# A change to a kernel

A Trainium2 kernel in raw Bass. Each change is traced through the code before it is run; then its result is given, and at the end why.

## The inputs

From the reference program:

~~~python
D_MODEL = 2048
BATCH = 1
SEQ = 256
DEPTH = 1
N_META = 16
CONV_CH = D_MODEL
CONV_WIDTH = 31
GLA_HEADS = 4
GLA_DK = D_MODEL // 2 // GLA_HEADS
GLA_DV = D_MODEL // GLA_HEADS
GLA_GATE_RANK = 16
GLA_TAU = 16.0
GLA_CHUNK = 64
PEER_HEADS = 8
PEER_NKEYS = 128
PEER_N = PEER_NKEYS * PEER_NKEYS
PEER_DK = 256
PEER_TOPK = 16
PEER_TOKEN_BLOCK = 128
EPS = 1e-6
COL_CONV = 2 * CONV_CH
COL_Q = GLA_HEADS * GLA_DK
COL_K = GLA_HEADS * GLA_DK
COL_V = GLA_HEADS * GLA_DV
COL_R = GLA_HEADS * GLA_DV
COL_A = GLA_GATE_RANK
COL_MERGE = 2 * D_MODEL
COL_TOTAL = COL_CONV + COL_Q + COL_K + COL_V + COL_R + COL_A + COL_MERGE
N_MEM = 256
N_MIXERS = 2
EXPAND = 2
INNER = EXPAND * D_MODEL
XA_HEADS = 4
XA_WIDTH = INNER // 4
XA_DIM = XA_WIDTH // XA_HEADS
MIX_WIDTH = INNER - XA_WIDTH
DN_HEAD_DIM = 128
DN_V_HEADS = MIX_WIDTH // DN_HEAD_DIM
DN_QK_HEADS = DN_V_HEADS // 2
DN_QK_WIDTH = DN_QK_HEADS * DN_HEAD_DIM
DN_CONV = 4
DN_CHUNK = 64
SB_HEAD_DIM = 128
SB_BLOCK = 128
def setup_inputs(seed=0):
    out = dict(first_inputs(seed))
    for name, value in second_inputs(seed + 1).items():
        if name != "x":
            out[name + "_2"] = value
    return out
def setup_inputs(seed=0):
    import zlib
    import numpy as np
    out = dict(_drawn_inputs(seed))
    spreads = {}
    factors = {'conv_ln_g': 2.966,
     'conv_ln_b': 3.087,
     'gla_norm_g': 3.449,
     'norm_g_2': 3.802,
     'mem_norm_g_2': 8.0,
     'xa_q_norm_g_2': 8.0,
     'xa_k_norm_g_2': 8.0,
     'dn_out_norm_g_2': 6.136}
    for name, (base, spread) in spreads.items():
        noise = np.random.default_rng([zlib.crc32(name.encode()), seed]).standard_normal(out[name].shape)
        drawn = base * np.exp(spread * noise) if base else spread * noise
        out[name] = __import__('jax').numpy.asarray(drawn.astype(out[name].dtype))
    for name, factor in factors.items():
        out[name] = (out[name] * factor).astype(out[name].dtype)
    return out
~~~

## The kernel

This version passes the check below. Parts that the changes do not touch are left out, as marked.

~~~python
import itertools
import math
from contextlib import ExitStack, contextmanager
import concourse.bass as bass
from concourse import mybir
F32 = mybir.dt.float32
U32 = mybir.dt.uint32
ALU = mybir.AluOpType
ACT = mybir.ActivationFunctionType
AX = mybir.AxisListType
ds = bass.ds
P = 128
D = 2048
KT = D // P
TX = 256
NM = 16
T = NM + TX
MT = TX // P
# ... lines 19 to 28 left out
C_Q = 2 * D
# ... lines 30 to 37 left out
GSUB = 16
PH, NKEY, PTOP = 8, 128, 16
CD = 1280
DH = 128
VH = 24
KH = 12
# ... lines 44 to 49 stand in the diff
DCONV = 4
PAR = {}
_at = 0
# ... lines 53 to 61 left out
def build(nc, a, out):
# ... lines 63 to 81 left out
    MEM = 35584
    with outer:
        def tensor(name, shape, dt=F32):
            return outer.enter_context(nc.sbuf_tensor(name, shape, dt))
        PS = outer.enter_context(nc.psum_tensor("PS", [P, BANKS, BANK], F32))
        ring = tensor("ring", [P, RING, KT, PW])
        ident = tensor("ident", [P, P])
# ... lines 89 to 96 left out
        mem = tensor("mem", [P, MEM])
# ... lines 98 to 119 left out
        def spot(at, *shape):
            return shaped(mem[:, at:at + math.prod(shape)], shape)
# ... lines 122 to 124 left out
        NT, NSUB = 2 * GH, GC // GSUB
# ... lines 126 to 140 left out
        rT, bT, S = spot(16896, KT, TX), spot(20992, NT, T), spot(23168, NT, GDV)
# ... lines 142 to 147 left out
        sums, ls, sqb = spot(20152, 2, TX), spot(23168, NT, T), spot(23168, KT, TX)
# ... lines 149 to 167 left out
        with phase() as c:
# ... lines 169 to 181 left out
            with nc.Block() as block:
# ... lines 183 to 202 left out
                def _(pool):
# ... lines 204 to 218 left out
                    for k in range(KT):
# ... lines 220 to 222 left out
                        else:
                            pool.wait_ge(lsum, k)
                            nc.gpsimd.tensor_tensor(sums[:, 0, :], sums[:, 0, :], conv_y[:, k, :], ALU.add).then_inc(lsum, 1)
                    pool.wait_ge(squared, 1)
                    for k in range(1, KT):
                        if k > 1:
                            pool.wait_ge(qsum, k - 1)
                        nc.gpsimd.tensor_tensor(sums[:, 1, :], sqb[:, 0, :] if k == 1 else sums[:, 1, :], sqb[:, k, :],
                                                ALU.add).then_inc(qsum, 1)
# ... lines 232 to 425 left out
                def _(act):
# ... lines 427 to 480 left out
                    for m, rows in enumerate((P, P, NM)):
                        nc.scalar.activation(ss[0:rows, 1, m:m + 1], ss[0:rows, 0, m:m + 1], ACT.Sqrt,
                                             bias=eps_c[0:rows, :], scale=1.0 / D).then_inc(rt_done, 1)
# ... lines 484 to 495 left out
                    for half in range(2):
                        evict_to(34 + 2 * half)
                        tb, col, _ = PAR["b_alpha"]
                        for t in range(4 * half, 4 * half + 4):
                            act.wait_ge(z_ready, t + 1)
                            nc.scalar.activation(bT[:, t, :], PS[:, t % 4, 0:T], ACT.Identity,
                                                 bias=par[:, tb, col + t:col + t + 1]).then_inc(z_out, 1)
# ... lines 503 to 555 left out
                def _(dve):
# ... lines 557 to 580 left out
                    def chunk_diffs(n):
# ... lines 582 to 587 left out
                        for sub in range(NSUB):
                            w = (sub + 1) * GSUB
                            r = ref[:, :, sub:sub + 1]
                            for half in range(2):
                                tt = slice(NT // 2 * half, NT // 2 * (half + 1))
                                nc.vector.tensor_tensor(ks(half, sub), r[:, tt, :].broadcast_to([P, NT // 2, w]), b[:, tt, 0:w],
                                                        ALU.subtract).then_inc(diffs, 1)
                            ins = nc.vector.tensor_tensor(qs[:, :, sub * GSUB:w], b[:, :, sub * GSUB:w],
                                                          r.broadcast_to([P, NT, GSUB]), ALU.subtract)
                        ins.then_inc(diffs, 1)
                    def ks_mul(n, half):
                        k0 = NM + n * GC
                        for sub in range(NSUB):
                            w = (sub + 1) * GSUB
                            x = ks(half, sub)
                            ins = nc.vector.tensor_tensor(x, x, kq[:, NT // 2 * half:NT // 2 * (half + 1), k0:k0 + w], ALU.mult)
                        ins.then_inc(muls, 1)
# ... lines 605 to 624 left out
                    def state(n, half):
                        dve.wait_ge(s_done, 2 * n + half + 1)
                        for t in range(4 * half, 4 * half + 4):
                            if n == 0:
                                ins = nc.vector.tensor_copy(S[:, t, :], PS[:, t % 4, :])
                            else:
                                ins = nc.vector.scalar_tensor_tensor(S[:, t, :], S[:, t, :], dec[:, t, :], PS[:, t % 4, :],
                                                                     ALU.mult, ALU.add)
                        ins.then_inc(s_out, 1)
# ... lines 634 to 664 left out
                    tb, col, _ = PAR["conv_b"]
                    for g in range(KT // 2):
                        dve.wait_ge(glu, 2 * g + 2)
                        for tap in range(CONV_W):
                            for j in (2 * g, 2 * g + 1):
                                src = hp[:, j % 4, tap:tap + TX]
                                w = cw[:, tap * KT + j:tap * KT + j + 1]
                                if tap == 0:
                                    ins = nc.vector.tensor_scalar(acc[:, j % 4, :], src, w, par[:, tb, col + j:col + j + 1],
                                                                  ALU.mult, ALU.add)
                                else:
                                    dve.wait_ge(taps_done, done - 1)
                                    dst = acc[:, j % 4, :] if tap < CONV_W - 1 else conv_y[:, j, :]
                                    ins = nc.vector.scalar_tensor_tensor(dst, src, w, acc[:, j % 4, :], ALU.mult, ALU.add)
                                ins.then_inc(taps_done, 1)
# ... lines 680 to 684 left out
                    nc.vector.scalar_tensor_tensor(bT, bT, 0.0, ls, ALU.min, ALU.subtract).then_inc(zchain, 1)
                    dve.wait_ge(zchain, 1)
                    for t in range(NT):
                        nc.vector.tensor_tensor_scan(bT[:, t, :], keep, bT[:, t, :], 0.0, ALU.mult, ALU.add).then_inc(zchain, 1)
                    dve.wait_ge(zchain, 1 + NT)
                    nc.vector.tensor_tensor(kdm, bT[:, :, NM - 1:NM].broadcast_to([P, NT, NM]), bT[:, :, 0:NM],
                                            ALU.subtract).then_inc(diffs, 1)
                    nc.vector.tensor_tensor(kd, bT[:, :, NM + GC - 1:NM + GC].broadcast_to([P, NT, GC]), bT[:, :, NM:NM + GC],
                                            ALU.subtract).then_inc(diffs, 1)
                    chunk_diffs(0)
                    dve.wait_ge(mean_done, 1)
                    nc.vector.tensor_scalar(mu, PS[:, 0, 0:TX], 1.0 / D, None, ALU.mult).then_inc(mu_ready, 1)
                    dve.wait_ge(mu_ready, 1)
                    nc.vector.tensor_tensor(conv_y, conv_y, mu.unsqueeze(1).broadcast_to([P, KT, TX]), ALU.subtract).then_inc(centred, 1)
# ... lines 699 to 756 left out
        hT, x1 = xnT, h_tok
        _o = [20736]
        def piece(*shape):
            _o[0] += math.prod(shape)
            return spot(_o[0] - math.prod(shape), *shape)
# ... lines 762 to 771 left out
        LOWEST = -3.0e38
        LINKS = 20
        WS = 5
# ... lines 775 to 781 stand in the diff
        with phase() as c:
            (x_in, g_in, k_in, m_in, f_in, kt_tr, kt_out, h_added, h_squares, ht_done, ht_out, m_squares, m_roots,
             m_scale, m_scaled, mt_done, mt_out, h_sum, h_roots, h_scale, xn_done, q_out, sc_done, sc_out, chain, max_ready,
# ... lines 785 to 797 left out
            with nc.Block() as block:
                @block.sync
                def _(sp):
# ... lines 801 to 808 left out
                    for i in range(NKEY):
# ... lines 810 to 812 left out
                        if i == 80:
                            sp.wait_ge(vd_used, 32)
                            sp.dma_start(frow, a["normf_g"].unsqueeze(0).broadcast_to([P, D])).then_inc(f_in, 16)
                            sp.dma_start(wab, a["dn_ab"]).then_inc(ab_in, 16)
# ... lines 817 to 820 left out
                def _(pool):
# ... lines 822 to 826 left out
                    nc.gpsimd.dma_start(grow, a["norm2_g"][0:1, :].broadcast_to([P, D])).then_inc(g_in, 16)
                    for n in range(HN):
                        pool.wait_ge(found, n + 1)
                        for j in range(PTOP):
# ... lines 831 to 834 left out
                            nc.gpsimd.indirect_dma_start(
                                Ug[:, at % US, :], None, a["peer_u"][0],
                                bass.IndirectOffsetOnAxis(ap=idx[:, n, j:j + 1], axis=0)).then_inc(u_in[at % US], 16)
                    pool.wait_ge(exp_ready, HN)
                    for n in range(HN):
                        for j in range(PTOP):
# ... lines 841 to 844 left out
                            nc.gpsimd.indirect_dma_start(
                                Vg[:, at % GS, :], None, a["peer_vg"],
                                bass.IndirectOffsetOnAxis(ap=idx[:, n, j:j + 1], axis=0)).then_inc(vg_in[at % GS], 16)
# ... lines 848 to 851 left out
                def _(pe):
# ... lines 853 to 955 left out
                    def pick_transposes(m):
# ... lines 957 to 964 left out
                        nc.tensor.transpose(PS[:, 5, 2 * P:3 * P], wall[:, m, :], ident[:, :]).then_inc(it_done, 1)
# ... lines 966 to 1008 left out
                def _(act):
# ... lines 1010 to 1115 left out
                    for m in range(MT):
# ... lines 1117 to 1121 left out
                        nc.scalar.activation(ssf[:, 2, m:m + 1], ssf[:, 0, m:m + 1], ACT.Sqrt, bias=eps_c[:, :], scale=1.0 / D).then_inc(f_roots, 1)
# ... lines 1123 to 1125 left out
                        nc.scalar.activation(ssf[:, 4, m:m + 1], ssf[:, 1, m:m + 1], ACT.Sqrt, bias=eps_c[:, :], scale=1.0 / D).then_inc(f_roots, 1)
# ... lines 1127 to 1132 left out
                def _(dve):
                    dve.wait_ge(x_in, 32)
                    for p in range(2 * RING):
# ... lines 1136 to 1138 left out
                        for m in range(MT):
                            dve.wait_ge(tile_ready, TPI + TPP * G_WO + MT * p + m + 1)
                            hc = h_tok[:, m, p * PW:(p + 1) * PW]
                            nc.vector.tensor_tensor(hc, hc, PS[:, (MT * p + m) % 4, 0:PW], ALU.add).then_inc(h_added, 1)
                    dve.wait_ge(h_squares, 4 * RING)
                    nc.vector.tensor_reduce(rs2[:, 0, :], ssp, axis=AX.X, op=ALU.add).then_inc(h_sum, 1)
# ... lines 1145 to 1151 left out
                    def search(n):
# ... lines 1153 to 1155 left out
                        def then(ins):
                            at[0] += 1
                            ins.then_inc(chain, 1)
# ... lines 1159 to 1206 left out
                        nc.vector.scalar_tensor_tensor(idx[:, n, :], picked[:, 0, :], float(NKEY), picked[:, 1, :],
                                                       ALU.mult, ALU.add).then_inc(found, 1)
# ... lines 1209 to 1229 left out
                    for n in range(HN):
                        runs = beside.get(n, ())
                        steps = itertools.chain.from_iterable(search(later) for later in runs)
                        for j in range(PTOP):
                            at = n * PTOP + j
                            dve.wait_ge(u_in[at % US], 16 * (at // US + 1))
                            nc.vector.tensor_tensor_reduce(out=Ug[:, at % US, :], in0=Ug[:, at % US, :],
                                                           in1=xn_tok[:, n // PH, :], scale=1.0, scalar=0.0, op0=ALU.mult,
                                                           op1=ALU.add, accum_out=dots[:, n % 2, j:j + 1]).then_inc(u_used, 1)
# ... lines 1239 to 1250 left out
                    for n in range(HN):
                        m, h = divmod(n, PH)
                        for j in range(PTOP):
# ... lines 1254 to 1258 left out
                            nc.vector.scalar_tensor_tensor(hc, Vg[:, at % GS, :], wall[:, m, h * PTOP + j:h * PTOP + j + 1], hc,
                                                           ALU.mult, ALU.add).then_inc(vg_used, 1)
                    dve.wait_ge(y_dense, 1)
                    dve.wait_ge(f_in, 16)
                    def add_dense(m):
                        hc = h_tok[:, m, 0:2 * BANK]
                        nc.vector.tensor_tensor(hc, hc, PS[:, 2 * m:2 * m + 2, :].rearrange("p b n -> p (b n)"),
                                                ALU.add).then_inc(y_added, 1)
                        hc, w = h_tok[:, m, 2 * BANK:CD], CD - 2 * BANK
                        nc.vector.tensor_tensor(hc, hc, PS[:, 4 + m, 0:w], ALU.add).then_inc(y_added, 1)
# ... lines 1269 to 1293 left out
                    for k in range(3, KT, 4):
                        dve.wait_ge(nt_done, k // 2 + 1)
                        for j in (k - 1, k):
                            nc.vector.tensor_scalar(hT[:, j, :], PS[:, j // 2, (j % 2) * TX:(j % 2 + 1) * TX], pcol("norm_g_2", j), None,
# ... lines 1298 to 1304 stand in the diff
        kx_f, vx_f = flat(kx), flat(vx)
        rest = flat(xT)[:, KT * TX:KT * T]
        VG, QG, LEV = 4, 2, 7
        NG = VH // VG
        NCOL = 3 * MT * VH
        col = rest[:, 0:NCOL].rearrange("p (a m h) -> p a m h", a=3, m=MT)
# ... lines 1311 to 1317 stand in the diff
        def z_of(t0, n):
            return [("z", 56 + t, 24 + t) for t in range(t0, t0 + n)]
        tiles = [("x", 48 + t, 48 + t) for t in range(8)]
# ... lines 1321 to 1334 left out
        before = [{kind: sum(1 for x in tiles[:n] if x[0] == kind) for kind in "xcz"} for n in range(NTILE + 1)]
# ... lines 1336 to 1362 left out
        Y, YT, NT_, dT = (quad(o_f, n) for n in range(4))
        att, Pb, u = (quad(mix_f, n) for n in range(3))
        kq = mix_f[:, 3072:4096].rearrange("p (t n) -> p t n", n=TX)
        No, vt = dT, Pb
# ... lines 1367 to 1370 left out
        kt = x_f[:, 2560:2816].rearrange("p (h n) -> p h n", n=P)
        lev = x_f[:, 2816:2816 + LEV * P].rearrange("p (l n) -> p l n", n=P)
        mneg = x_f[:, 2816 + LEV * P:2816 + (LEV + 1) * P]
# ... lines 1374 to 1380 stand in the diff
        rto = kx_f[:, 1024:2048].rearrange("p (t n) -> p t n", n=TX)
        gsel = vx_f[0:VH, 0:1024].rearrange("p (h n) -> p h n", n=TX)
        SC, XS = DH ** -0.5, XD ** -0.5
        norm_jobs = [(kx[:, :, :], 2, 1.0 / XD, "xa_k_norm_g_2"), (A2[:, 48:56, :], 2, 1.0 / XD, "xa_q_norm_g_2")]
        norm_jobs += [(A2[:, 8 * n:8 * n + 8, :], 1, 1.0, None) for n in range(3)]
        def q4(bank):
            return PS[:, bank, :].rearrange("p (h n) -> p h n", n=P)
        def cast4(x):
            return x.broadcast_to([P, VG, P])
        def colg(which, m, i):
            return col[:, which, m, VG * i:VG * (i + 1)].unsqueeze(2)
        def pair(x):
# ... lines 1393 to 1398 stand in the diff
             p_ready, pt_done, pt_out, xo_done, xo_out, copied, sel_ready, rows_done, kqk_done, d_ready, dec_ready,
             qx_ready, n_ready, no_ready, p_done, p_out, y_done, y_out, tr_done, vt_out, u_done, u_out, st_done, s1_out,
             r_ready, ks_done, o_done, o_out, kd_ready, fixed, o_squares, o_summed, o_roots, o_inverse, o_normed,
             o2_taken, stored) = (sem("s2_" + n) for n in (
                "hlog_in", "ab_done", "ab_out", "tile_done", "conv_chain", "silu_done",
# ... lines 1404 to 1410 left out
            with nc.Block() as block:
                @block.sync
                def _(sp):
                    sp.dma_start(hlog[:, 0:1], a["dn_a_log_2"].rearrange("o h -> h o")).then_inc(hin, 16)
                    sp.dma_start(hlog[:, 1:2], a["dn_dt_bias_2"].rearrange("o h -> h o")).then_inc(hin, 16)
# ... lines 1416 to 1441 left out
                def _(pool):
                    at = [0]
                    def link(ins):
                        at[0] += 1
                        ins.then_inc(mchain, 1)
# ... lines 1447 to 1464 left out
                    for i in range(NG):
                        for l in range(LEV):
                            for m in range(MT):
# ... lines 1468 to 1473 left out
                                nc.gpsimd.tensor_tensor(No[:, m, :, :], NT_[:, m, :, :],
                                                        lev[:, l:l + 1, :].broadcast_to([P, VG, P]), ALU.mult).then_inc(no_ready, 1)
                @block.tensor
                def _(pe):
                    at = [0, 0]
                    def fill(name):
                        assert plan[at[0]][0] == name, (plan[at[0]], name)
                        at[0] += 1
                        while at[1] < upto[at[0] - 1]:
# ... lines 1483 to 1493 left out
                            ins = nc.tensor.matmul(bank_of(n), wts[:, n % WS, k, :], hT[:, k, :], start=(k == 0),
                                                   stop=(k == KT - 1))
                            if k == KT - 1:
                                ins.then_inc(tile_done, 1)
# ... lines 1498 to 1508 left out
                    def out_sums(i):
                        pe.wait_ge(o_squares, i + 1)
                        for g in range(VG):
                            last = nc.tensor.matmul(PS[:, 4 + g // 2, (g % 2) * TX:(g % 2 + 1) * TX], ones[:, :],
# ... lines 1513 to 1522 stand in the diff
                    pe.wait_ge(ab_out, 1)
                    pe.wait_ge(gchain, 1)
                    pe.wait_ge(bchain, 6)
# ... lines 1526 to 1532 stand in the diff
                    fill("n1")
                    for h in range(XH):
                        if h == 0:
                            pe.wait_ge(normed, 16)
                        else:
                            pe.wait_ge(xo_out, h)
                        for m in range(MT):
                            for d in range(2):
                                last = nc.tensor.matmul(PS[:, 4, m * TX:(m + 1) * TX],
                                                        A2[:, 48 + 2 * h + d, m * P:(m + 1) * P], kx[:, 2 * h + d, :],
                                                        start=(d == 0), stop=(d == 1))
                        last.then_inc(s_done, 1)
                        fill(f"s{h}")
                        if h == 2:
                            norm_sums(2)
                        if h == 0:
                            pe.wait_ge(tout, 1)
                        else:
                            pe.wait_ge(pt_out, h)
                        pe.wait_ge(p_ready, MT * (h + 1))
                        for m in range(MT):
                            for j in range(MT):
                                last = nc.tensor.transpose(PS[:, 5, j * TX + m * P:j * TX + (m + 1) * P],
                                                           xs[:, MT * h + m, j * P:(j + 1) * P], ident[:, :])
# ... lines 1557 to 1571 left out
                    for i in range(NG):
# ... lines 1573 to 1592 left out
                        for l in range(LEV):
                            for m in range(MT):
# ... lines 1595 to 1600 left out
                                for h in range(VG):
                                    rhs = ident[:, :] if l == 0 else Y[:, m, h, :]
# ... lines 1603 to 1606 left out
                            if l:
                                if l == 1 and i:
                                    pe.wait_ge(o_roots, i)
# ... lines 1610 to 1621 stand in the diff
                        for m in range(MT):
                            for h in range(VG):
                                last = nc.tensor.transpose(PS[:, m, h * P:(h + 1) * P], vg[:, h, m * P:(m + 1) * P],
                                                           ident[:, :])
                            if m == 0:
                                for w in range(QG):
                                    last = nc.tensor.transpose(PS[:, 2, w * P:(w + 1) * P], kq[:, w, 0:P], ident[:, :])
# ... lines 1629 to 1632 left out
                        for h in range(VG):
                            last = nc.tensor.matmul(PS[:, 4, h * P:(h + 1) * P], YT[:, 0, h, :], vt[:, 0, h, :],
# ... lines 1635 to 1691 left out
                def _(act):
                    at = [0]
                    def drain(name):
                        for n in range(at[0], finished_before(name)):
                            kind, _, dst = tiles[n]
                            had = before[n][kind]
                            if kind == "x":
                                act.wait_ge(tile_done, n // 2 * 2 + 2)
                                nc.scalar.activation(A2[:, dst, :], bank_of(n), ACT.Copy).then_inc(xq_taken, 1)
                            elif kind == "c":
                                act.wait_ge(conv_chain, DCONV * (had + 1))
                                nc.scalar.activation(A2[:, dst, :], dacc[:, had % 4, :], ACT.Silu).then_inc(silu_done, 1)
# ... lines 1704 to 1713 left out
                    def norm_roots(n):
# ... lines 1715 to 1719 left out
                        nc.scalar.activation(rtj[:, 0:w, :], PS[:, 0:w // 2, :].rearrange("p b (t n) -> p (b t) n", n=TX),
                                             ACT.Sqrt, bias=eps_c[:, :], scale=scale).then_inc(roots, 1)
                    def out_squares(i):
# ... lines 1723 to 1727 left out
                        nc.scalar.activation(sqo[:, :, :], A2[:, 24 + VG * i:24 + VG * (i + 1), :], ACT.Square).then_inc(o_squares, 1)
                    def out_roots(i):
                        act.wait_ge(o_summed, i + 1)
                        if i:
                            act.wait_ge(o_normed, VG * i)
                        nc.scalar.activation(rto[:, :, :], PS[:, 4:6, :].rearrange("p b (t n) -> p (b t) n", n=TX), ACT.Sqrt,
# ... lines 1734 to 1753 stand in the diff
                        "p (a m h) -> p a m h", a=2, m=MT), ACT.Copy).then_inc(tout, 1)
                    act.wait_ge(tout, 1)
                    nc.scalar.activation(col[:, 2, :, :], col[:, 0, :, :], ACT.Exp).then_inc(tout, 1)
                    act.wait_ge(xq_taken, 8)
                    norm_squares(1)
                    norm_roots(1)
                    drain("n1")
                    for h in range(XH):
                        for m in range(MT):
                            n = MT * h + m
                            act.wait_ge(mx, 2 * MT * (h + 1))
                            nc.scalar.activation(xs[:, n, :], PS[:, 4, m * TX:(m + 1) * TX], ACT.Exp,
                                                 bias=red[:, 1, n:n + 1], scale=XS, accum_out=red[:, 2, n:n + 1]).then_inc(e_done, 1)
                        drain(f"s{h}")
                        act.wait_ge(pt_done, h + 1)
                        nc.scalar.activation(pT[:, MT * h:MT * (h + 1), :], PS[:, 5, :].rearrange("p (j n) -> p j n", n=TX),
                                             ACT.Copy).then_inc(pt_out, 1)
                        drain(f"t{h}")
                        act.wait_ge(xo_done, h + 1)
                        nc.scalar.activation(A2[:, 48 + 2 * h:50 + 2 * h, :], PS[:, 4, :].rearrange("p (d n) -> p d n", n=TX),
                                             ACT.Copy).then_inc(xo_out, 1)
# ... lines 1775 to 1793 left out
                    for i in range(NG):
# ... lines 1795 to 1802 left out
                        nc.scalar.activation(kq[:, 0:QG, :], A2[:, 4 * i + QG:4 * i + 2 * QG, :], ACT.Copy).then_inc(copied, 1)
                        nc.scalar.activation(kq[:, QG:2 * QG, :], A2[:, 4 * i:4 * i + QG, :], ACT.Copy).then_inc(copied, 1)
                        act.wait_ge(silu_done, 24 + VG * (i + 1))
                        nc.scalar.activation(vg[:, :, :], A2[:, 24 + VG * i:24 + VG * (i + 1), :], ACT.Copy).then_inc(copied, 1)
# ... lines 1807 to 1813 left out
                        nc.scalar.activation(qd, q4(1), ACT.Exp).then_inc(dec_ready, 1)
# ... lines 1815 to 1817 left out
                        for l in range(LEV):
                            for m in range(MT):
                                act.wait_ge(p_done, i * (LEV * MT) + (l * MT + m + 1))
                                nc.scalar.activation(Pb[:, m, :, :], q4(m), ACT.Copy).then_inc(p_out, 1)
# ... lines 1822 to 1824 left out
                        nc.scalar.activation(kt, PS[:, 2, 0:QG * P].rearrange("p (h n) -> p h n", n=P), ACT.Copy).then_inc(vt_out, 1)
                        act.wait_ge(y_out, i * (LEV * MT) + LEV * MT)
                        nc.scalar.activation(vt[:, 0, :, :], q4(0), ACT.Copy).then_inc(vt_out, 1)
                        act.wait_ge(tr_done, i * 2 + 2)
                        nc.scalar.activation(vt[:, 1, :, :], q4(1), ACT.Copy).then_inc(vt_out, 1)
                        drain(f"g{i}c0")
                        act.wait_ge(st_done, i + 1)
                        nc.scalar.activation(S1, q4(5), ACT.Copy).then_inc(s1_out, 1)
                        drain(f"g{i}c2")
                        for m in range(MT):
# ... lines 1835 to 1837 left out
                            nc.scalar.activation(A2[:, 24 + VG * i:24 + VG * (i + 1), m * P:(m + 1) * P], q4(m), ACT.Copy).then_inc(o_out, 1)
# ... lines 1839 to 1848 left out
                def _(dve):
                    at = [0]
                    def evict(n):
                        kind, wt, dst = tiles[n]
                        had = before[n][kind]
                        if kind == "c":
# ... lines 1855 to 1858 left out
                            for d in range(DCONV):
                                j = PD - d
                                tap = dcw[:, j * (CQKV // P) + wt:j * (CQKV // P) + wt + 1]
                                if d == 0:
                                    ins = nc.vector.tensor_scalar(to, src, tap, None, ALU.mult)
                                else:
                                    dve.wait_ge(conv_chain, DCONV * had + d)
                                    ins = nc.vector.scalar_tensor_tensor(to[:, d:], src[:, 0:TX - d], tap, to[:, d:],
                                                                         ALU.mult, ALU.add)
                                ins.then_inc(conv_chain, 1)
                        elif kind == "z":
# ... lines 1870 to 1872 left out
                            nc.vector.tensor_tensor(A2[:, dst, :], A2[:, dst, :], zt[:, had % 4, :], ALU.mult).then_inc(gated, 1)
# ... lines 1874 to 1889 left out
                    def out_scale(i, h):
                        dve.wait_ge(o_roots, i + 1)
                        nc.vector.reciprocal(rto[:, h, :], rto[:, h, :]).then_inc(o_inverse, 1)
                        dve.wait_ge(o_inverse, VG * i + h + 1)
                        x = A2[:, 24 + VG * i + h, :]
# ... lines 1895 to 1897 left out
                    dve.wait_ge(bchain, 6)
                    dve.wait_ge(mchain, 2)
                    link = []
                    def step(ins):
# ... lines 1902 to 1908 stand in the diff
                    norm_scale(1)
                    for h in range(XH):
                        for m in range(MT):
# ... lines 1912 to 1929 left out
                    drain("v0")
                    norm_scale(4)
                    drain("g0a")
                    for i in range(NG):
                        if i == 0:
                            dve.wait_ge(xo_done, XH)
                            dve.wait_ge(tout, 2)
                            dve.wait_ge(mchain, 4)
                        else:
                            dve.wait_ge(rows_done, 2 * i)
                        nc.vector.tensor_tensor(gsel, gcT.unsqueeze(1).broadcast_to([VH, VG, TX]),
                                                ident[0:VH, VG * i:VG * (i + 1)].unsqueeze(2).broadcast_to([VH, VG, TX]),
                                                ALU.mult).then_inc(sel_ready, 1)
                        if i:
                            dve.wait_ge(o_done, 2 * i)
                        for m in range(MT):
                            dve.wait_ge(rows_done, i * 2 + (m + 1))
                            nc.vector.tensor_tensor(dT[:, m, :, :], q4(m), cast4(colg(0, m, i)), ALU.subtract).then_inc(d_ready, 1)
                            dve.wait_ge(d_ready, i * 5 + (2 * m + 1))
                            nc.vector.scalar_tensor_tensor(dT[:, m, :, :], dT[:, m, :, :], 0.0,
                                                           mneg.unsqueeze(1).broadcast_to([P, VG, P]), ALU.min,
                                                           ALU.add).then_inc(d_ready, 1)
                        nc.vector.tensor_tensor(kdl[:, :, :], q4(0)[:, :, P - 1:P], colg(0, 0, i), ALU.subtract).then_inc(d_ready, 1)
                        for m in range(MT):
                            dve.wait_ge(dec_ready, i * 4 + (m + 1))
                            dve.wait_ge(kqk_done, i * 2 + (m + 1))
                            kk, qk = q4(2 + m)[:, 0:QG, :], q4(2 + m)[:, QG:2 * QG, :]
# ... lines 1957 to 1964 left out
                        idb = ident[:, :].unsqueeze(1).broadcast_to([P, VG, P])
                        for m in range(MT):
                            dve.wait_ge(p_done, i * (LEV * MT) + (m + 1))
                            nc.vector.tensor_tensor(YT[:, m, :, :], idb, No[:, m, :, :], ALU.subtract).then_inc(fixed, 1)
                            dve.wait_ge(p_out, i * (LEV * MT) + (m + 1))
                            nc.vector.tensor_tensor(Y[:, m, :, :], idb, Pb[:, m, :, :], ALU.subtract).then_inc(y_out, 1)
                        dve.wait_ge(dec_ready, i * 4 + 4)
                        for w in range(QG):
                            per = VG // QG
# ... lines 1974 to 1976 left out
                        for m in range(MT):
                            nc.vector.tensor_scalar(att[:, m, :, :], att[:, m, :, :], SC, None, ALU.mult).then_inc(qx_ready, 1)
                        drain(f"g{i}p0")
# ... lines 1980 to 1989 stand in the diff
                            if l < LEV - 1:
                                drain(f"g{i}p{l}")
                        dve.wait_ge(u_done, i * 2 + 1)
                        nc.vector.tensor_tensor(u[:, 0, :, :], q4(4), cast4(colg(1, 0, i)), ALU.mult).then_inc(u_out, 1)
# ... lines 1994 to 1998 left out
                        nc.vector.tensor_tensor(u[:, 1, :, :], q4(3), cast4(colg(2, 1, i)), ALU.mult).then_inc(r_ready, 1)
                        dve.wait_ge(r_ready, i * 2 + 1)
                        nc.vector.tensor_tensor(vt[:, 1, :, :], vt[:, 1, :, :], u[:, 1, :, :], ALU.subtract).then_inc(r_ready, 1)
                        drain(f"g{i}c3")
                        dve.wait_ge(u_done, i * 2 + 2)
                        nc.vector.tensor_tensor(u[:, 1, :, :], q4(2), cast4(colg(1, 1, i)), ALU.mult).then_inc(u_out, 1)
                        drain(f"g{i}c5")
                    for h in range(VG):
# ... lines 2007 to 2009 left out
                    for i in range(4):
                        for cg in range(2):
                            for m in range(MT):
                                dve.wait_ge(tile_ready, KV_END + i * TPI + 4 * cg + 2 + m + 1)
                                xc = x1[:, m, i * 2 * PW + cg * PW:i * 2 * PW + (cg + 1) * PW]
                                nc.vector.tensor_tensor(xc, xc, PS[:, cg * MT + m, 0:PW], ALU.add).then_inc(o2_taken, 1)
_NAMES = ['x', 'meta_tokens', 'norm1_g', 'w_in', 'w_alpha2', 'b_alpha', 'conv_w', 'conv_b', 'conv_ln_g',
# ... lines 2017 to 2020 left out
def kernel(**inputs):
# ... lines 2022 to 2026 left out
    given = {name: np.asarray(inputs[name]) for name in _NAMES}
    dn, w2 = given.pop("dn_w_in_2")[0], given.pop("w_out_2")[0]
    peer_v = given.pop("peer_v")[0]
    w_in, w_co, w_go = (given.pop(name)[0] for name in ("w_in", "w_conv_out", "w_gla_out"))
    cols = [w_in[:, at + j * P:at + (j + 1) * P] for j in range(KT) for at in (0, D)]
    cols += [w_in[:, at + j * P:at + (j + 1) * P] for at in (C_K, C_Q) for j in range(GH * GDK // P)]
    cols += [w_in[:, at + j * P:at + (j + 1) * P] for at in (C_V, C_R) for j in range(KT)]
    for at, w in ((C_MERGE, w_co), (C_MERGE + D, w_go)):
        for j in range(KT):
            cols += [w_in[:, at + j * P:at + (j + 1) * P], w[:, j * P:(j + 1) * P]]
    given["first_tiles"] = np.stack([x.reshape(KT, P, P).transpose(1, 0, 2) for x in cols])
    given["w_alow"] = w_in[:, C_A:C_MERGE].reshape(KT, P, GRANK).transpose(1, 0, 2)
    par = np.zeros((P, 2, P), np.float32)
    for name, (t, at, rows) in PAR.items():
        par[:, t, at:at + rows] = (given[name] if name == "norm2_g" else given.pop(name)).reshape(rows, P).T
    given["params"] = par
    given["conv_taps"] = given.pop("conv_w")[0].reshape(CONV_W * KT, P).T
    given["dn_taps"] = given.pop("dn_conv_w_2")[0].reshape(-1, P).T
# ... lines 2045 to 2051 stand in the diff
        arrays[f"in_{name}"] = v
        a[name] = nc.dram_tensor(f"in_{name}", v.shape, mybir.dt.from_np(v.dtype), kind="ExternalInput").ap()
    out = nc.dram_tensor("out", (1, TX, D), F32, kind="ExternalOutput").ap()
    build(nc, a, out)
    r = run_bass_kernel_spmd(nc, [arrays], core_ids=[0])
    return r.results[0]["out"]
~~~

## The check

Each version is built for the chip and then run in the instruction-level simulator with its race detector on. The run must end, and the outputs must be finite and agree with the reference within bounds. A version can fail by a data race, a semaphore race, a deadlock, NaN or inf, wrong values, a read of memory that it has not written, or a refusal by the build. The simulator fills memory that was never written with NaN and refuses most reads of bytes that still belong to an earlier tile. The race detector takes semaphore waits and drains, with what follows from them, as order. Queue order serves between TensorE's matmuls and transposes, except in the row-tile case below; on another engine it does not order a compute instruction's write after an earlier compute instruction's read, whatever the distance. It also counts as data races, when nothing orders them, two engines on one PSUM bank and 32-partition quadrant, reads included; two matmuls from different row tiles of one tiling mode into one bank and quadrant; and two Pool instructions in which different Q7 cores both read or both write the same 16 partitions, the cores being counted from each operand's start partition. A wait on an engine's compute instruction covers its earlier compute instructions. Most reads of SBUF or PSUM bytes last written under another tensor's name are refused, padding included.

## Change 1, to the kernel above

~~~diff
--- before.py
+++ after.py
@@ -44,6 +44,8 @@
 CQKV = 2 * KH * DH + VH * DH
 C_AB = CQKV
 C_XQ = CQKV + 2 * VH
+B_AT = 32
+AB = B_AT + VH
 XH, XD = 4, 256
 C_Z = C_XQ + XH * XD
 INNER = 2 * D
@@ -775,7 +777,7 @@
         wts = ring[:, :, :, :].rearrange("p s k n -> p (s k n)")[:, 0:WS * KT * P].rearrange("p (s k n) -> p s k n", k=KT, n=P)
         wt_in = [sem(f"wt_in{s}") for s in range(WS)]
         ab_in = sem("wab_in")
-        wab = spot(4096 + 3328, KT, 2 * VH)
+        wab = spot(4096 + 3200, KT, AB)
         beside = {0: (2, 3), 1: (4, 5), 2: (6, 7)}
         beside.update({n: (n + 5,) for n in range(3, HN - 5)})
         FIRST_HOT = 12
@@ -1298,7 +1300,7 @@
                                                     ALU.mult).then_inc(nt_out, 1)
                     for m in range(MT):
                         nc.vector.tensor_scalar(x1[:, m, :], y_tok[:, m, :], ssf[:, 3, m:m + 1], None, ALU.mult)
-        A2, abT = spot(16640, 56, TX), mem[0:VH, 30976:31488].rearrange("p (a n) -> p a n", n=TX)
+        A2, abT = spot(16640, 56, TX), mem[0:AB, 30976:31232]
         dacc = ring_f[:, 10240:11264].rearrange("p (s n) -> p s n", n=TX)
         zt = ring_f[:, 11264:12288].rearrange("p (s n) -> p s n", n=TX)
         x_f, mix_f, o_f = ring_f[:, 12288:16384], flat(mixT), flat(oT)
@@ -1311,7 +1313,7 @@
         hlog = rest[0:VH, NCOL:NCOL + 3]
         kdl = rest[:, NCOL + 4:NCOL + 4 + VG].rearrange("p (h o) -> p h o", o=1)
         red = rest[:, NCOL + 16:NCOL + 16 + 3 * XH * MT].rearrange("p (a n) -> p a n", a=3)
-        gcT = abT[:, 0, :]
+        gcT, betaT = abT[0:VH, :], abT[B_AT:AB, :]
         PD = DCONV - 1
         def v_of(g):
             return [("c", 24 + VG * g + j, 24 + VG * g + j) for j in range(VG)]
@@ -1374,7 +1376,7 @@
         tmpa, keep2 = x_f[0:VH, 0:TX], x_f[0:VH, TX:2 * TX]
         sqj = o_f[:, 0:2048].rearrange("p (t n) -> p t n", n=TX)
         rtj = o_f[:, 2048:4096].rearrange("p (t n) -> p t n", n=TX)
-        wab = o_f[:, 3328:4096].rearrange("p (k n) -> p k n", n=2 * VH)
+        wab = o_f[:, 3200:4096].rearrange("p (k n) -> p k n", n=AB)
         xs = mix_f[:, 0:2048].rearrange("p (n m) -> p n m", m=TX)
         pT = mix_f[:, 2048:4096].rearrange("p (n m) -> p n m", m=TX)
         sqo = kx_f[:, 0:1024].rearrange("p (t n) -> p t n", n=TX)
@@ -1393,6 +1395,15 @@
             return x.unsqueeze(2).broadcast_to([P, QG, VG // QG, P])
         def by_pair(x):
             return x.rearrange("p (a b) n -> p a b n", b=VG // QG)
+        HALF = P // 2
+        def cols_of(x, l, side):
+            return x.rearrange("p (b s n) -> p b s n", s=2, n=1 << l)[:, :, side, :]
+        def cols4(x, l, side):
+            return x.rearrange("p h (b s n) -> p h b s n", s=2, n=1 << l)[:, :, :, side, :]
+        def packed(bank, l, h):
+            return PS[:, bank, h * HALF:(h + 1) * HALF].rearrange("p (b n) -> p b n", n=1 << l)
+        def packed4(bank, l):
+            return PS[:, bank, 0:VG * HALF].rearrange("p (h b n) -> p h b n", h=VG, n=1 << l)
         with phase() as c:
             (hin, ab_done, ab_out, tile_done, conv_chain, silu_done, z_silu, gated, xq_taken,
              squares, summed, roots, inverse, normed, bchain, gchain, dchain2, mchain, ttr, tout, s_done, mx, e_done, rcp,
@@ -1513,10 +1524,8 @@
                                                     sqo[:, g, :], start=True, stop=True)
                         last.then_inc(o_summed, 1)
                     pe.wait_ge(ab_in, 16)
-                    for n in range(2):
-                        for k in range(KT):
-                            last = nc.tensor.matmul(PS[0:VH, 4 + n, 0:TX], wab[:, k, n * VH:(n + 1) * VH], hT[:, k, :],
-                                                    start=(k == 0), stop=(k == KT - 1))
+                    for k in range(KT):
+                        last = nc.tensor.matmul(PS[0:AB, 4, 0:TX], wab[:, k, :], hT[:, k, :], start=(k == 0), stop=(k == KT - 1))
                     last.then_inc(ab_done, 1)
                     norm_sums(0)
                     fill("x0")
@@ -1526,7 +1535,7 @@
                     for m in range(MT):
                         nc.tensor.transpose(PS[:, 5, m * VH:(m + 1) * VH], gcT[:, m * P:(m + 1) * P], ident[0:VH, 0:VH])
                         last = nc.tensor.transpose(PS[:, 5, (MT + m) * VH:(MT + m + 1) * VH],
-                                                   abT[:, 1, m * P:(m + 1) * P], ident[0:VH, 0:VH])
+                                                   betaT[:, m * P:(m + 1) * P], ident[B_AT:AB, B_AT:AB])
                     last.then_inc(ttr, 1)
                     fill("n0")
                     norm_sums(1)
@@ -1610,12 +1619,12 @@
                                 for m in range(MT):
                                     pe.wait_ge(p_out, i * (LEV * MT) + (l * MT + m + 1))
                                     for h in range(VG):
-                                        last = nc.tensor.matmul(PS[:, 4 + m, h * P:(h + 1) * P], Pb[:, m, h, :],
-                                                                YT[:, m, h, :], start=True, stop=True)
+                                        last = nc.tensor.matmul(packed(4 + m, l, h), Pb[:, m, h, :],
+                                                                cols_of(YT[:, m, h, :], l, 1), start=True, stop=True)
                                     if l < LEV - 1:
                                         for h in range(VG):
-                                            last = nc.tensor.matmul(PS[:, 2 + m, h * P:(h + 1) * P],
-                                                                    YT[:, m, h, :], Pb[:, m, h, :],
+                                            last = nc.tensor.matmul(packed(2 + m, l, h), YT[:, m, h, :],
+                                                                    cols_of(Pb[:, m, h, :], l, 0),
                                                                     start=True, stop=True)
                                     last.then_inc(y_done, 1)
                                 fill(f"g{i}y{l}")
@@ -1734,20 +1743,20 @@
                                              bias=eps_c[:, :], scale=1.0 / DH).then_inc(o_roots, 1)
                     norm_squares(0)
                     act.wait_ge(ab_done, 1)
-                    nc.scalar.activation(abT[:, :, :], PS[0:VH, 4:6, 0:TX], ACT.Copy).then_inc(ab_out, 1)
+                    nc.scalar.activation(abT, PS[0:AB, 4, 0:TX], ACT.Copy).then_inc(ab_out, 1)
                     norm_roots(0)
                     act.wait_ge(hin, 32)
                     act.wait_ge(ab_out, 1)
                     act.wait_ge(mchain, 2)
-                    nc.scalar.activation(abT[:, 0, :], abT[:, 0, :], ACT.Identity, bias=hlog[:, 1:2]).then_inc(bchain, 1)
+                    nc.scalar.activation(gcT, gcT, ACT.Identity, bias=hlog[:, 1:2]).then_inc(bchain, 1)
                     act.wait_ge(bchain, 1)
-                    nc.scalar.activation(tmpa, abT[:, 0, :], ACT.Abs).then_inc(bchain, 1)
+                    nc.scalar.activation(tmpa, gcT, ACT.Abs).then_inc(bchain, 1)
                     act.wait_ge(bchain, 2)
                     nc.scalar.activation(tmpa, tmpa, ACT.Exp, scale=-1.0).then_inc(bchain, 1)
                     act.wait_ge(bchain, 3)
                     nc.scalar.activation(tmpa, tmpa, ACT.Ln, bias=1.0).then_inc(bchain, 1)
                     nc.scalar.activation(hlog[:, 2:3], hlog[:, 0:1], ACT.Exp).then_inc(bchain, 1)
-                    nc.scalar.activation(abT[:, 1, :], abT[:, 1, :], ACT.Sigmoid).then_inc(bchain, 1)
+                    nc.scalar.activation(betaT, betaT, ACT.Sigmoid).then_inc(bchain, 1)
                     drain("n0")
                     act.wait_ge(ttr, 1)
                     nc.scalar.activation(col[:, 0:2, :, :], PS[:, 5, 0:2 * MT * VH].rearrange(
@@ -1902,7 +1911,7 @@
                         link.append(1)
                         ins.then_inc(dchain2, 1)
                         dve.wait_ge(dchain2, len(link))
-                    step(nc.vector.scalar_tensor_tensor(tmpa, abT[:, 0, :], 0.0, tmpa, ALU.max, ALU.add))
+                    step(nc.vector.scalar_tensor_tensor(tmpa, gcT, 0.0, tmpa, ALU.max, ALU.add))
                     step(nc.vector.tensor_scalar(tmpa, tmpa, hlog[:, 2:3], -1.0, ALU.mult, ALU.mult))
                     nc.vector.tensor_tensor_scan(gcT, keep2, tmpa, 0.0, ALU.mult, ALU.add).then_inc(gchain, 1)
                     drain("n1")
@@ -1980,10 +1989,12 @@
                         for l in range(1, LEV):
                             for m in range(MT):
                                 dve.wait_ge(y_done, i * ((LEV - 1) * MT) + ((l - 1) * MT + m + 1))
-                                ins = nc.vector.tensor_tensor(YT[:, m, :, :], YT[:, m, :, :], q4(4 + m), ALU.subtract)
+                                y = cols4(YT[:, m, :, :], l, 1)
+                                ins = nc.vector.tensor_tensor(y, y, packed4(4 + m, l), ALU.subtract)
                                 if l < LEV - 1:
                                     ins.then_inc(fixed, 1)
-                                    ins = nc.vector.tensor_tensor(Y[:, m, :, :], Y[:, m, :, :], q4(2 + m), ALU.subtract)
+                                    y = cols4(Y[:, m, :, :], l, 0)
+                                    ins = nc.vector.tensor_tensor(y, y, packed4(2 + m, l), ALU.subtract)
                                 ins.then_inc(y_out, 1)
                             if i and 1 <= l <= VG:
                                 out_scale(i - 1, l - 1)
@@ -2045,7 +2056,9 @@
     given["peer_vd"], given["peer_vg"] = peer_v[:, 0:CD], peer_v[:, CD:]
     wide = np.concatenate([dn[:, 0:CQKV], dn[:, C_XQ:]], axis=1)
     given["dn_tiles"] = wide.reshape(KT, P, -1, P).transpose(2, 1, 0, 3)
-    given["dn_ab"] = dn[:, C_AB:C_XQ].reshape(KT, P, 2 * VH).transpose(1, 0, 2)
+    pads = np.zeros((D, B_AT - VH), np.float32)
+    ab = np.concatenate([dn[:, C_AB:C_AB + VH], pads, dn[:, C_AB + VH:C_XQ]], axis=1)
+    given["dn_ab"] = ab.reshape(KT, P, AB).transpose(1, 0, 2)
     given["out2_panels"] = w2.reshape(2, KT, P, 4, 2, PW).transpose(3, 4, 0, 2, 1, 5).reshape(16, P, KT, PW)
     for name, v in given.items():
         v = np.ascontiguousarray(v)
~~~

### Trace

1. The hunks in order:
   - B_AT = 32, AB = 56.
   - The phase-2 `wab` view moves from 4096+3328 to 4096+3200 in `mem`, with 56 columns per k.
   - `abT` becomes `mem[0:56, 30976:31232]`. It was 24 partitions by 512 columns.
   - `gcT` is partitions 0:24 of it, and the new `betaT` is partitions 32:56.
   - The phase-3 `wab` becomes `o_f[:, 3200:4096]`.
   - New helpers: `HALF`, `cols_of`, `cols4`, `packed`, `packed4`.
   - One 16-step matmul group goes into `PS[0:56, 4, 0:256]`. Before, two groups used banks 4 and 5.
   - The beta transposes read `betaT` with `ident[32:56, 32:56]` and write bank 5.
   - The level matmuls write packed 64-column halves in banks 4+m and 2+m.
   - ScalarE operands are renamed to `abT`, `gcT` and `betaT`.
   - One VectorE operand is renamed to `gcT`.
   - The VectorE level updates touch half the columns.
   - The host pads `dn_ab` with 8 zero columns.

2. `wab` sizes. 16 × 56 = 896 and 3200 + 896 = 4096, so both views end where the old ones did (3328 + 768 = 4096). The DMA source has shape (128, 16, 56), which equals the destination. The view gains columns 7296:7424 of `mem`. What held them before the i == 80 load depends on layout lines that are left out, so nothing is claimed there. In phase 3, does anything printed overwrite 3200:3328 before the a/b matmuls? `norm_squares(0)` uses `sqj`, which is 0:2048. `norm_roots(0)` writes `rtj` after `ab_done`. Job 0 has 8 tiles summed in pairs, hence plausibly w = 4 and columns 2048:3072. The `ab_done` wait in the same ScalarE stream comes before `norm_roots(0)` whatever w is, so this closes.

3. The a/b product. `wab[:, k, :]` has 56 stationary columns, and the output is 56 partitions by 256 columns in bank 4, which is 1 KiB of the 2 KiB bank. start holds only at k = 0, so this is one accumulation group. Rows 0:24 are a, rows 24:32 come from the zero pads, and rows 32:56 are b, matching the host's concatenate order. ScalarE copies all 56 rows after `ab_done`, so `abT` is fully written and finite. Both sides start at partition 0. `last.then_inc(ab_done, 1)` still fires once.

4. The ScalarE chain. `gcT` is rewritten in place after `ab_out` and `mchain`, using the bias in `hlog` on partitions 0:24. The counts on `bchain` are Identity 1, Abs 2, Exp 3, Ln 4, `hlog` Exp 5, Sigmoid 6. TensorE waits for 6, unchanged. The Sigmoid on 32:56 starts on a 32-partition boundary and reads bytes covered by `ab_out`. The VectorE scan writes `gcT` and then `gchain`, and TensorE waits for it. Values and producers close.

5. The transposes into bank 5:
   `nc.tensor.transpose(PS[:, 5, m * VH:(m + 1) * VH], gcT[...], ident[0:VH, 0:VH])`
   `last = nc.tensor.transpose(PS[:, 5, (MT + m) * VH:...], betaT[...], ident[B_AT:AB, B_AT:AB])`
   Operand legality: `betaT` and the identity slice both start at partition 32 with 24 rows. The diagonal block `ident[32:56, 32:56]` is a 24 × 24 identity, so the values are right.
   Columns for m = 0 are gcT 0:24 and beta 48:72. For m = 1 they are gcT 24:48 and beta 72:96. They are disjoint, and all lie in bank 5 on all 128 partitions.

6. Which row tiles do these use? A contraction over 24 rows occupies one 32-row strip. The Trainium skill's TensorE page takes the row tile from the operands' SBUF start partition, so gcT uses row tile 0 and betaT row tile 32. Output starts at partition 0 over 128 partitions for both, so the column extent is the same and the tiling mode is one: 32 rows by 128 columns. Before the change both sources started at partition 0, so every transpose was in row tile 0 and queue order served.

7. Is the new pair ordered by anything? The waits `ab_out`, `gchain` and `bchain` all stand before the loop. Inside it nothing separates gcT's transpose from beta's, and the only increment is `last.then_inc(ttr, 1)` after the loop. The sequence is row tile 0, 32, 0, 32, giving three adjacent crossings. The Trainium skill's PSUM page states that different row tiles may not access one bank at the same time, that software must synchronise them, and that writes to one bank and quadrant from different row tiles of one tiling mode raise the collision. Disjoint columns do not help, since the unit is bank by quadrant. The TensorE page's in-order completion of matmuls does not remove their overlap, and different row groups are exactly the case that runs concurrently. The check likewise excludes row tiles from queue order. The suspicion stands: every pair here overlaps in all four quadrants of bank 5, unordered.

8. Packed levels, shapes. For l = 1, `cols_of` gives [128, 32, 2] and `packed` gives 64 columns as [32, 2]. For l = 3 both are [8, 8]. For l = 6 both are [1, 64]. Four heads use 256 columns of one bank. `cols4` gives [P, 4, b, n], equal to `packed4`. VectorE reads one PSUM input and one SBUF input and writes SBUF in place elementwise. Every PSUM element it reads was written by that level's matmuls.

9. Packed levels, mathematics. At l = 0, `YT = I - No` and `Y = I - Pb`, so `No` is the transpose of the level's strictly lower part and `Pb` is N. At level l the update is Y N_l Y, whose rows lie in side 1 and columns in side 0 of each 2^(l+1) block. Y therefore changes only in side-0 columns, and YT only in side-1 columns. `Pb.T @ YT[side 1]` and `YT.T @ Pb[side 0]` produce exactly these. Does the early YT update spoil the second product? `dve.wait_ge(y_done, ...)` comes after both matmul sets. At the last level only YT is updated, as before. `fixed` and `y_out` keep their counts, so this closes.

10. Weighing. Padding, widths, semaphore counts and the half-column algebra hold on the printed lines. The one fault followed to its end is the pair in step 5: moving beta to partition 32 puts its transposes in another row tile, against the same bank and quadrants as gcT's, with no wait between. It is unconditional and occurs once early in the third phase, before any output. The forecast is a reported data race.

Verdict before the run: it fails with a data race (chance of passing: 4 in 100).

### Result

The version failed with a data race.

~~~text
PsumBankConflict: PSUM bank conflict (core 0): PE WRITE(PS) and the earlier PE WRITE(PS) both use PSUM bank 5, partitions 0-31, and nothing orders them: the earlier instruction is PE instruction #4737 and engine PE is only synchronized with PE instructions through #4672. PSUM collision: two Tensor Engine matmuls from different row tiles (stationary operands at SBUF partitions 0 and 32, tiling mode 32x128) write the same PSUM bank quadrant (partitions 0-127 and 0-127) without ordering. The PE array runs different row tiles of one tiling mode concurrently; on trn2 this is NRT error 1004 (PSUM_COLLISION) at 4 or more fp32 columns per matmul and silently wrong sums at 1-2 columns.
Prior Instruction I-15031 :  PE Matmult wait:S[s2_beta_chain]>=6 out=[dt.float32@PS_set+2560:[[4096, 128], [1, 24]]] in=[dt.float32@ident_set:[[128, 24], [1, 24]], dt.float32@mem_set+30976:[[35584, 24], [1, 128]]] start_tensor_calc=True stop_tensor_calc=True is_transpose=True tile_size=(32, 128) tile_position=(0, 0) 
Current Instruction I-15032 :  PE Matmult out=[dt.float32@PS_set+2608:[[4096, 128], [1, 24]]] in=[dt.float32@ident_set+4128:[[128, 24], [1, 24]], dt.float32@mem_set+1169664:[[35584, 24], [1, 128]]] start_tensor_calc=True stop_tensor_calc=True is_transpose=True tile_size=(32, 128) tile_position=(32, 0) 
~~~

## Trying a fix

Step 7 found this fault: I-15031 is the gcT transpose at tile_position (0, 0), written at PS_set+2560, and I-15032 is the betaT transpose at (32, 0), written at PS_set+2608. Both lie in bank 5. One 56-row transpose per m leaves a single row tile.

~~~diff
--- before.py
+++ after.py
@@ -1534,7 +1534,6 @@
                     pe.wait_ge(bchain, 6)
                     for m in range(MT):
-                        nc.tensor.transpose(PS[:, 5, m * VH:(m + 1) * VH], gcT[:, m * P:(m + 1) * P], ident[0:VH, 0:VH])
-                        last = nc.tensor.transpose(PS[:, 5, (MT + m) * VH:(MT + m + 1) * VH],
-                                                   betaT[:, m * P:(m + 1) * P], ident[B_AT:AB, B_AT:AB])
+                        last = nc.tensor.transpose(PS[:, 5, 2 * B_AT * m:2 * B_AT * m + AB],
+                                                   abT[:, m * P:(m + 1) * P], ident[0:AB, 0:AB])
                     last.then_inc(ttr, 1)
                     fill("n0")
@@ -1760,6 +1759,6 @@
                     drain("n0")
                     act.wait_ge(ttr, 1)
-                    nc.scalar.activation(col[:, 0:2, :, :], PS[:, 5, 0:2 * MT * VH].rearrange(
-                        "p (a m h) -> p a m h", a=2, m=MT), ACT.Copy).then_inc(tout, 1)
+                    nc.scalar.activation(col[:, 0:2, :, :], PS[:, 5, 0:2 * MT * B_AT].rearrange(
+                        "p (m a h) -> p a m h", a=2, m=MT)[:, :, :, 0:VH], ACT.Copy).then_inc(tout, 1)
                     act.wait_ge(tout, 1)
                     nc.scalar.activation(col[:, 2, :, :], col[:, 0, :, :], ACT.Exp).then_inc(tout, 1)
~~~

Both transposes now start at partition 0 and write columns 0:56 and 64:120 of bank 5. The copy takes 0:24 and 32:56 of each 64, so it reads only written columns. Rows 24:32 of abT are finite zeros covered by ab_out, and ttr and tout keep their counts. The risks are the permuted three-dimensional PSUM read and a later fault in the packed levels, whose algebra closes on the printed lines. Chance of passing: 86 in 100.

The patched version passed the check.

The run confirms that 56-row transposes from partition 0 pass the check; the patched version was not run on a chip. The patch cures the fault: gcT and beta share one transpose per m, and it adds no wait. It gives up only the separate beta transpose, so the eight pad rows are transposed too, and their columns 24:32 and 88:96 are left out of the copy. No run tested the packed levels alone.

## Why change 1 failed

The start partition of a TensorE operand fixes its row tile, and by the Trainium skill's PSUM page different row tiles may not access one bank at the same time without synchronisation. In the passing kernel `abT[:, 1, ...]` also started at partition 0, so all four transposes shared one row tile and queue order served.

The fault is real on a chip: the PSUM page and the message both give error 1004 at 4 or more fp32 columns, and each transpose writes 24 (not run).

The trace in hindsight. The forecast of the trace was right. Step 7, resting on step 6, decided it. Recounted, the message agrees with step 5: ident+4128 is 32 × 128 + 32, mem+1169664 is 32 × 35584 + 30976, and the offsets match columns 0 and 48 of bank 5. Step 2 guessed w = 4 from left-out lines but closed on the `ab_done` wait; what held `mem` columns 7296:7424 before the load was left open there. The patched version keeps the padded `wab`, the 56-row product and the packed levels, and it passed, which bears out steps 2 to 4, 8 and 9 for this check.

To carry over. When a TensorE operand moves to another 32-partition start, check every matmul or transpose that writes the same PSUM bank and quadrant: different row tiles of one tiling mode need a wait or an explicit drain between them, or separate banks or quadrants, even with disjoint columns, unless one instruction from a common start can replace them.
